# A change to a kernel

A Trainium2 kernel in raw Bass. Each change is traced through the code before it is run; then its result is given, and at the end why.

## The inputs

From the reference program:

~~~python
D_MODEL = 2048
BATCH = 1
SEQ = 1024
DEPTH = 2
DEC_BATCH = 8
DEC_SEQ = 1
PAST_LEN = 8192
PAGE_SIZE = 128
N_A_LAYERS = DEPTH // 2
N_B_LAYERS = DEPTH - N_A_LAYERS
LRU_WIDTH = D_MODEL
LRU_BLOCKS = 8
LRU_BLOCK_W = LRU_WIDTH // LRU_BLOCKS
CONV_W = 4
LRU_C = 8.0
HEAD_DIM = 64
N_Q_HEADS = D_MODEL // HEAD_DIM
N_KV_HEADS = 8
GROUP = N_Q_HEADS // N_KV_HEADS
ATT_WIDTH = N_Q_HEADS * HEAD_DIM
KV_WIDTH = N_KV_HEADS * HEAD_DIM
WINDOW = 128
BLOCK = WINDOW
N_BUCKETS = 32
MAX_DISTANCE = 128
RMS_EPS = 1e-6
NEG_INF = -1e30
kernel_name = "yoco_rglru_swa_sink_decoder_step"
_drawn_inputs = setup_inputs
def setup_inputs(seed: int = 0) -> dict:
    key = jax.random.key(seed)
    ks = jax.random.split(key, 32)
    def nrm(k, shape, scale):
        return jax.random.normal(k, shape, jnp.float32) * scale
    win_rows = min(WINDOW, PAST_LEN)
    u = jax.random.uniform(ks[10], (N_A_LAYERS, LRU_WIDTH), jnp.float32, 0.9, 0.999)
    s = u ** (1.0 / LRU_C)
    a_lambda = jnp.log(s) - jnp.log1p(-s)
    return {
        "x_prompt": nrm(ks[0], (BATCH, SEQ, D_MODEL), 1.0),
        "x_sample": nrm(ks[1], (DEC_BATCH, DEC_SEQ, D_MODEL), 1.0),
        "state_conv": nrm(ks[2], (N_A_LAYERS, DEC_BATCH, CONV_W - 1, LRU_WIDTH), 1.0),
        "state_h": nrm(ks[3], (N_A_LAYERS, DEC_BATCH, LRU_WIDTH), 0.5),
        "cache_k": nrm(ks[4], (DEC_BATCH, win_rows, N_KV_HEADS, HEAD_DIM), 1.0),
        "cache_v": nrm(ks[5], (DEC_BATCH, win_rows, N_KV_HEADS, HEAD_DIM), 1.0),
        "a_norm_pre": 1.0 + nrm(ks[6], (N_A_LAYERS, D_MODEL), 0.05),
        "a_norm_post": 1.0 + nrm(ks[7], (N_A_LAYERS, D_MODEL), 0.05),
        "a_w_in": nrm(ks[8], (N_A_LAYERS, D_MODEL, 2 * LRU_WIDTH), D_MODEL ** -0.5),
        "a_conv_w": nrm(ks[9], (N_A_LAYERS, CONV_W, LRU_WIDTH), CONV_W ** -0.5),
        "a_conv_b": nrm(ks[11], (N_A_LAYERS, LRU_WIDTH), 0.02),
        "a_w_r": nrm(ks[12], (N_A_LAYERS, LRU_BLOCKS, LRU_BLOCK_W, LRU_BLOCK_W), LRU_BLOCK_W ** -0.5),
        "a_b_r": nrm(ks[13], (N_A_LAYERS, LRU_WIDTH), 0.02),
        "a_w_i": nrm(ks[14], (N_A_LAYERS, LRU_BLOCKS, LRU_BLOCK_W, LRU_BLOCK_W), LRU_BLOCK_W ** -0.5),
        "a_b_i": nrm(ks[15], (N_A_LAYERS, LRU_WIDTH), 0.02),
        "a_lambda": a_lambda,
        "a_w_out": nrm(ks[16], (N_A_LAYERS, LRU_WIDTH, D_MODEL), LRU_WIDTH ** -0.5),
        "kv_norm": 1.0 + nrm(ks[17], (D_MODEL,), 0.05),
        "w_kv": nrm(ks[18], (D_MODEL, 2 * KV_WIDTH), D_MODEL ** -0.5),
        "b_norm_pre": 1.0 + nrm(ks[19], (N_B_LAYERS, D_MODEL), 0.05),
        "b_norm_post": 1.0 + nrm(ks[20], (N_B_LAYERS, D_MODEL), 0.05),
        "b_w_qg": nrm(ks[21], (N_B_LAYERS, D_MODEL, 2 * ATT_WIDTH), D_MODEL ** -0.5),
        "b_sinks": nrm(ks[22], (N_B_LAYERS, N_Q_HEADS), 1.0),
        "b_w_out": nrm(ks[23], (N_B_LAYERS, ATT_WIDTH, D_MODEL), ATT_WIDTH ** -0.5),
        "rel_bias_table": nrm(ks[24], (N_BUCKETS, N_Q_HEADS), 0.5),
    }
def setup_inputs(seed=0):
    import zlib
    import numpy as np
    out = dict(_drawn_inputs(seed))
    spreads = {}
    factors = {'a_b_r': 8.0, 'a_b_i': 7.35, 'b_sinks': 7.483}
    for name, (base, spread) in spreads.items():
        noise = np.random.default_rng([zlib.crc32(name.encode()), seed]).standard_normal(out[name].shape)
        drawn = base * np.exp(spread * noise) if base else spread * noise
        out[name] = __import__('jax').numpy.asarray(drawn.astype(out[name].dtype))
    for name, factor in factors.items():
        out[name] = (out[name] * factor).astype(out[name].dtype)
    return out
~~~

## The kernel

This version passes the check below. Parts that the changes do not touch are left out, as marked.

~~~python
from contextlib import ExitStack
import concourse.bass as bass
import concourse.mybir as mybir
import numpy as np
F32 = mybir.dt.float32
F32R = mybir.dt.float32r
ALU = mybir.AluOpType
ACT = mybir.ActivationFunctionType
AXX = mybir.AxisListType.X
P = 128
D = 2048
SEQ = 1024
# ... lines 13 to 19 left out
BLK = 128
NBLK = SEQ // BLK
HD = 64
NH = D // HD
# ... lines 24 to 29 left out
NEG = -1e30
BW = 3 * BLK
# ... lines 32 to 39 left out
def bucket_one_hot():
# ... lines 41 to 44 left out
    b = np.where(n < exact, n, np.minimum(large, NBUCKET - 1))
    row = np.zeros((NBUCKET + 1, BW), np.float32)
    row[NBUCKET, :BW] = NEG
    for j in range(BLK, 2 * BLK):
        row[b[2 * BLK - 1 - j], j] = 1.0
        row[NBUCKET, j] = 0.0
# ... lines 51 to 55 left out
def program(nc, t, ctx):
    def sb(name, shape, dt=F32, where=ctx):
        return where.enter_context(nc.sbuf_tensor(name, shape, dt))
    def dram(name, shape):
        return nc.dram_tensor(name, shape, F32, kind="Internal").ap()
    def sem(name):
        return ctx.enter_context(nc.semaphore(name))
# ... lines 63 to 67 left out
    bias_blk = dram("bias_blk", (NH, BLK, 2 * BLK))
# ... lines 69 to 71 left out
    wland = sb("wland", [P, NQ, 2, QK, P], where=z)[:, :, 1]
# ... lines 73 to 75 left out
    keh = sb("keh", [P, SEQ], F32R, where=z)
    kel = sb("kel", [P, SEQ], F32R, where=z)
# ... lines 78 to 89 left out
    ocols = sb("ocols", [P, KT, NOC], where=z)
# ... lines 91 to 93 left out
    nsk = sb("nsk", [P, NH])
    nsks = sb("nsks", [HD, 4])
    z = ExitStack()
    xr = sb("xr", [P, 4, D], where=z)
    with ExitStack() as zp:
        xp = sb("xp", [NROW, D], where=zp)
    dg = sb("dg", [P, 16, P], where=z)
    ohx = sb("ohx", [NBUCKET + 1, BW], where=z)
    tab = sb("tab", [NBUCKET + 1, NH], where=z)
    sxs = sb("sxs", [P, 2, 16], where=z)
    spt = sb("spt", [P, 4, KT], where=z)
    z.close()
    z = ExitStack()
    u = sb("u", [P, 4 + NT], where=z)
    cv = sb("cv", [P, 2, NT], where=z)
    gs = sb("gs", [P, NT], where=z)
    h = sb("h", [P, 2, NT], where=z)
    rc = sb("rc", [P, 2, NT], where=z)
    g1 = u[:, 3:3 + NT]
    csp = sb("csp", [P, 2, 2, 2, TG], F32R, where=z)
    z.close()
    z = ExitStack()
    acc = sb("acc", [P, NT], where=z)
    stg = sb("stg", [P, 4, 2, NT], where=z)
    rows = sb("rows", [NOC, D], where=z)
    z.close()
    z = ExitStack()
    k1 = sb("k1", [P, NT], where=z)
    vn = sb("vn", [P, NBLK, 2, 2, HD], F32R, where=z)
    q = sb("q", [P, 2, NT], where=z)
    qa = sb("qa", [P, 4 * BLK], F32R, where=z)
    qb = sb("qb", [P, 4 * BLK], F32R, where=z)
    gb = sb("gb", [P, NT], where=z)
    bb = sb("bb", [P, 2, 2, 2 * BLK], where=z)
    pp = sb("pp", [P, 2, 2, 2 * BLK], where=z)
    pt = sb("pt", [P, 2, 2 * BLK], F32R, where=z)
# ... lines 130 to 136 stand in the diff
    z.close()
    fin = stg[:, 2:4].rearrange("p a b n -> p (a b n)")
    kcv = k1[:, 0:SEQ].rearrange("p (b n) -> p b n", n=P)
    kst = raw[:, 0:2].rearrange("p a b c -> p (a b) c")
    sp_, spT = kvo[0:HD, 0, :], kvo[:, 1, 0:HD]
    qzd = qz[:].rearrange("p (b s) -> p b s", s=72)
    ps = ctx.enter_context(nc.psum_tensor("ps", [P, 8, 512], F32))
    SETS = (0, 3)
    OC_BANKS = (2, 5, 6, 7)
    FIRST = [(c, kq) for pair in ((0, 1), (2,), (3,)) for c in ((1, 0, 2) if pair == (3,) else (0, 2, 1)) for kq in pair]
    FIRST_BANK = (0, 3, 6)
    FIRST_DONE = [max(n for n, (c, _) in enumerate(FIRST) if c == m) + 1 for m in range(3)]
    X0, X1 = 6, 7
    S = {n: sem(n) for n in (
        "held const_in par_in tab_in x_in0 x_in1 x_in2 x_in3 x_turned par_mm par_turned x_squared x_squared2 w_gain0 x_hi x_lo w_gain x_sum xt_out "
        "dve_step act_step bias_mm bias_sb bias_out blk_out root_in root_done diag diag_mm rstd_ready tab_ready raw0 "
        "raw1 raw2 raw3 w_gained w_hi w_split w_used psum_read ri_done r_read i_read i_turned cv_ready conv_hi conv_lo "
        "gs_ready gt_ready w_ready root y_ready y_out0 y_out1 o_sq o_out0 o_out1 acc_ready norm_mm land_in0 land_in1 "
        "land_in2 land_in3 stage_hi stage_used x1_ready x1_scaled x1_back x1_sum x1_sq x1_out0 x1_out1 x1_out2 x1_out3 "
        "oc_ready oc_turned oc_sb state_out s_done s_read negm p_exp p_ready p_turned pt_ready o_done o_read b_in0 "
        "b_in1 v_turned v_hi v_lo kv_ready pt_lo o_low kv_out yb_out0 yb_out1 fin_ready fin_turned fin_sb last_sq fin_out0 "
        "fin_out1 fin_out2 fin_out3 ys_out smp_k_in smp_v_in smp_b_in smp_q smp_pe smp_act smp_dve ones_ready b_used w_hi2 x1_hi x1_lo x1_acc ke_hi ke_lo q_head q_hi q_lo").split()}
    LAND = [S[f"land_in{i}"] for i in range(NQ)]
    RAW = [S[f"raw{i}"] for i in range(NQ)]
    G1_SLOTS = (2, 3, 2, 3)
    CREDIT = NQ
    Q_O1 = 16 * A_ITERS
    Q_O1B = Q_O1 + 64
# ... lines 165 to 190 left out
    class Chain:
# ... lines 192 to 198 left out
        def link(self, op):
            self.step(op)
            self.wait()
# ... lines 202 to 213 left out
    SLOT = [[25, 26, 28, 29, 30, 33, 34, 35], [36, 37, 38, 42, 43, 44, 45, 46],
# ... lines 215 to 217 left out
    NBC = len(B_CHUNKS)
    block = ctx.enter_context(nc.Block())
    @block.sync
    def _(sp):
# ... lines 222 to 228 left out
        sp.dma_start(nsk[:], bass.AP(t["b_sinks"].tensor, 0, [[0, P], [1, NH]])).then_inc(S["tab_in"], 16)
# ... lines 230 to 244 left out
        def chunk(w, col, base, order=range(NQ)):
            for j, kq in enumerate(order):
                quarter(j, w[:, kq * QK:(kq + 1) * QK, bass.ds(col, P)], base + j - NQ)
# ... lines 248 to 295 left out
        def group(i, first):
            for c, (what, j) in enumerate(B_CHUNKS):
                if what == "q":
                    sp.wait_ge(S["b_used"], i * 4 + j + 1)
                    sp.dma_start(bb[:, j % 2, :, :], bias_blk[bass.ds(i * 8 + j * 2, 2)].rearrange("h q k -> q h k"))\
                        .then_inc(S[f"b_in{j % 2}"], 16)
                if c == 5:
                    if not first:
                        sp.wait_ge(S["smp_dve"], i * 3 - 2)
                    for r0, n, j0 in ((1, P - 1, BLK), (0, 1, 2 * BLK - 1)):
# ... lines 306 to 341 left out
        for n in range(KT, 2 * KT):
            sp.wait_ge(S["fin_sb"], n + 3)
            sp.dma_start(yp[n - KT, :, RA // BLK:NBLK, :], stg[:, n % 2, n // 2 % 2, 0:SEQ - RA].rearrange("p (b c) -> p b c", c=P))\
# ... lines 345 to 353 left out
    def _(pool):
        pool.sem_inc(S["w_split"], CREDIT)
        pool.memset(ones[:], 1.0).then_inc(S["ones_ready"], 1)
        def split(slot, loads, free, count, gain, k0, also=None, gained=None, scaled=None):
# ... lines 358 to 364 left out
            hi, lo, w = wsp[:, slot, 0], wsp[:, slot, 1], raw[:, slot]
            if gain is None:
                pool.tensor_copy(hi, w).then_inc(S["w_hi"], 1)
                hold(pool, S["w_hi"], count)
                pool.tensor_tensor(lo, w, hi.bitcast(F32), ALU.subtract).then_inc(S["w_split"], 1)
# ... lines 370 to 378 left out
            pool.tensor_tensor(lo, w, hi.bitcast(F32), ALU.subtract).then_inc(S["w_split"], 1)
# ... lines 380 to 386 left out
        def block_splits(i, first):
            n = i * A_SPLITS
            for c in range(3):
                for j in range(NQ):
                    if first and c == 0:
                        first_gain(j)
                        hi, lo, w = wsp[:, j, 0], wsp[:, j, 1], raw[:, j]
                        pool.tensor_copy(hi, w).then_inc(S["w_hi"], 1)
                        hold(pool, S["w_hi"], j + 1)
                        pool.tensor_tensor(lo, w, hi.bitcast(F32), ALU.subtract).then_inc(S["w_split"], 1)
# ... lines 397 to 423 left out
        def group(i, chunks):
            for c in chunks:
                for j in range(NQ):
                    n = i * 40 + (c * NQ + j + 1)
                    hold(pool, RAW[j], (i * NBC + (c + 1 + loads[j])) * 16)
                    hi, lo, w = wsp[:, j, 0], wsp[:, j, 1], wland[:, j]
# ... lines 430 to 438 left out
                    pool.tensor_tensor(lo, w, hi.bitcast(F32), ALU.subtract).then_inc(S["w_split"], 1)
# ... lines 440 to 448 left out
    def _(pe):
# ... lines 450 to 489 left out
        def gemm(c, w0, which, ready, parts=None, slots=range(NQ), order=range(NQ),
                 scored=None, cols=A_COLS):
# ... lines 492 to 518 left out
        def gates(i, g, m):
# ... lines 520 to 523 left out
            for gate in range(2):
                pe.wait_ge(S["r_read" if gate == 0 else "i_read"], i * 6 + g * 2 + m + 1)
                for k in range(2):
                    for n, (wh, xh) in enumerate(((0, 0), (0, 1), (1, 0))):
                        col = k * 256 + m * P
                        w = wsp[:, gate, wh].rearrange("p a b -> p (a b)")[:, col:col + P]
# ... lines 530 to 636 left out
        def scores(i, j, b):
            n, c = i * 32 + j * NBLK + b, SLOT[j][b] // 8
# ... lines 639 to 645 left out
            lo, ring = max(b - 1, 0) * BLK, slice(b % 4 * BLK, b % 4 * BLK + BLK)
            for hf, queries in enumerate((qa, qb)):
                for n, ke in enumerate((keh, kel)):
                    op = pe.matmul(ps[:, bank + hf, (BLK if b == 0 else 0):2 * BLK], queries[:, ring], ke[:, lo:(b + 1) * BLK],
                                   start=(n == 0), stop=(n == 1))
            op.then_inc(S["s_done"], 1)
        def turn(i, j, b):
            n = i * 32 + j * NBLK + b
# ... lines 654 to 658 left out
            for hf in range(2):
                for kt in range(1 if b == 0 else 0, 2):
                    op = pe.transpose(ps[:, X0, (hf * 2 + kt) * P:(hf * 2 + kt + 1) * P],
                                      pp[:, b % 2, hf, kt * P:(kt + 1) * P], ident[:])
            op.then_inc(S["p_turned"], 1)
        def mix(i, j, b):
            n = i * 32 + j * NBLK + b
            pe.wait_ge(S["pt_lo"], n + 2)
            pe.wait_ge(S["o_read"], n + 1)
            first = 1 if b == 0 else 0
            for kt in range(first, 2):
                v = vn[:, b - 1 + kt, j // 2].rearrange("p v d -> p (v d)")
                for part, p in enumerate((pt[:, :, :], ptl[:, :, :])):
                    op = pe.matmul(ps[:, X1, 0:2 * BLK], v, p[:, :, kt * P:(kt + 1) * P],
                                   start=(kt == first and part == 0), stop=(kt == 1 and part == 1))
            op.then_inc(S["o_done"], 1)
        def turn_kv(i):
# ... lines 676 to 678 left out
            for b in range(NBLK):
                op = pe.transpose(ps[:, X0 + b // 4, (b % 4) * P:(b % 4 + 1) * P], gb[:, b * BLK:(b + 1) * BLK], ident[:])
            pe.transpose(ps[0:NB, 3, 0:P], gb[:, SEQ:NT], ident[:])
            pe.transpose(ps[:, 3, P:2 * P], k1[:, SEQ - BLK:SEQ], ident[:])
# ... lines 683 to 685 left out
            pe.wait_ge(S["o_read"], i * 32 + 33)
            pe.wait_ge(S["pt_lo"], i * 32 + 33)
            pe.wait_ge(S["smp_k_in"], i * 32 + 32)
            for b in range(NB):
                op = pe.transpose(ps[:, X0 + b // 4, (b % 4) * P:(b % 4 + 1) * P], kcv[:, b, :], ident[:])
            op.then_inc(S["smp_pe"], 1)
        def sample_scores(i):
            pe.wait_ge(S["smp_q"], i * 4 + 4)
            pe.wait_ge(S["smp_act"], i * 4 + 2)
            for b in range(NB):
                op = pe.matmul(ps[0:HD, X0, 0:P], qz[:, b * HD:(b + 1) * HD], kst[:, b, :], start=(b == 0), stop=(b == NB - 1))
            op.then_inc(S["smp_pe"], 1)
        def sample_probs(i):
            hold(pe, S["smp_dve"], i * 3 + 2)
            pe.transpose(ps[:, X0, P:P + HD], sp_, ident[0:HD, 0:HD]).then_inc(S["smp_pe"], 1)
        def sample_mix(i):
            pe.wait_ge(S["smp_act"], i * 4 + 4)
            pe.wait_ge(S["smp_v_in"], i * 32 + 32)
            for b in range(NB):
                op = pe.matmul(ps[:, X1, b * NB:(b + 1) * NB], kcv[:, b, :], spT[:, b * NB:(b + 1) * NB], start=True, stop=True)
            op.then_inc(S["smp_pe"], 1)
        def body(i, first):
            parts = [{} for _ in range(NBC)]
            def at(slot, f):
                parts[slot // 8].setdefault(slot % 8, []).append(f)
            at(2 * 8 + 2, lambda: turn_kv(i))
            at(9 * 8 + 3, lambda: sample_turn(i))
            at(9 * 8 + 5, lambda: sample_scores(i))
# ... lines 714 to 726 stand in the diff
                    continue
                scored = None
                if 3 <= c - 1 <= 8:
                    scored = i * 32 + sum(s < c * 8 for at_j in SLOT for s in at_j) + 1
                if c == 3:
                    pe.wait_ge(S["kv_ready"], i + 1)
                gemm(i * NBC + c + C_B, i * 40 + c * NQ + W_B, c % 2, None, parts[c], scored=scored, cols=B_COLS)
            sample_mix(i)
        for i in range(B_ITERS):
            body(i, i == 0)
        def final_turn(k, n):
            b0, slot = SETS[n % 2] + 1, fin[:, (k % 6) * RA:(k % 6 + 1) * RA]
            pe.wait_ge(S["fin_ready"], n + 1)
            pe.wait_ge(S["fin_sb"], n + 1)
            blocks = RA // BLK if n < KT else NBLK - RA // BLK
            for b in range(blocks):
                op = pe.transpose(ps[:, b0 + b // 4, (b % 4) * P:(b % 4 + 1) * P], slot[:, b * BLK:(b + 1) * BLK], ident[:])
            if n >= KT:
                op = pe.transpose(ps[0:NB, b0 + 1, 0:P], slot[:, RB - NB:RB], ident[:])
            op.then_inc(S["fin_turned"], 1)
        def samples_read():
            pe.wait_ge(S["smp_act"], 4 * B_ITERS)
            pe.wait_ge(S["smp_dve"], 3 * B_ITERS)
        first_chunks(C_O2, W_O2, KT, samples_read)
        out_chunk(3 + C_O2, 3 * NQ + W_O2, 1, HEAD)
        with pe.Fori(2, O_ITERS) as i:
            for m in range(2):
                out_chunk(i * 2 + m + C_O2, i * 8 + m * NQ + W_O2, m, HEAD)
# ... lines 755 to 768 left out
    def _(act):
# ... lines 770 to 803 left out
        def x_square(n):
            w = P if n < 8 else NB
            xt = xr[0:w, n % 4, :]
            act.activation(xt, xt, ACT.Square, accum_out=sxs[0:w, 0, n:n + 1]).then_inc(S["x_squared"], 1)
        def gain(i, c, j):
# ... lines 809 to 811 left out
            for k in range(QK):
                w = raw[:, slot, k, :]
                op = act.activation(w, w, ACT.Copy, scale=prm[:, j * QK + k, R_GPRE:R_GPRE + 1])
# ... lines 815 to 836 left out
        act.activation(spt[:, 1, :], spt[:, 0, :], ACT.Exp, scale=-1.0).then_inc(S["root_done"], 1)
        act.wait_ge(S["bias_out"], 16)
        act.dma_start(bias_blk[:, :, :], bass.AP(bias_row.tensor, BLK - 1, [[BW, NH], [-1, BLK], [1, 2 * BLK]]))\
# ... lines 840 to 842 left out
        def gate_tanh(src, n, which, cols=A_COLS):
            for g, (at, w) in enumerate(cols):
                act.wait_ge(S["gs_ready"], n * GROUPS + g + 1)
                act.activation(ps[:, SETS[which] + g, 0:w], src[:, at:at + w], ACT.Tanh, scale=0.5)\
# ... lines 847 to 853 left out
        def recurrent(i, last):
# ... lines 855 to 869 left out
            for g in range(GROUPS):
                for m in range(2):
# ... lines 872 to 875 left out
                    act.activation(hm, ps[:, X0, 0:TG], ACT.Tanh, bias=hbr[:, bass.ds(k, 1)], scale=0.5).then_inc(S["r_read"], 1)
                    hold(act, S["ri_done"], u0 + 3)
                    act.activation(ps[:, X1, 0:TG], ps[:, X1, 0:TG], ACT.Tanh, bias=hbi[:, bass.ds(k, 1)], scale=0.5)\
                        .then_inc(S["i_turned"], 1)
                    hold(act, S["r_read"], i * 6 + g * 2 + m + 2)
                    own.step(act.activation(rc[:, m, grp(g)], hm, ACT.Exp, bias=nsp4[:, bass.ds(k, 1)], scale=nsp4[:, bass.ds(k, 1)]))
                    hold(act, S["act_step"], i * A_STEPS + own.n)
                    own.step(act.activation(hm, hm, ACT.Tanh, bias=sp2[:, bass.ds(k, 1)], scale=sp2[:, bass.ds(k, 1)]))
# ... lines 884 to 942 left out
        def first_pass(c_base, done, lo):
            with act.Fori(lo, O_ITERS - 1) as i:
# ... lines 945 to 1019 left out
        sk = t["sample_k"].rearrange("b o h d -> (b o) (h d)")
        sv = t["sample_v"].rearrange("b o h d -> (b o) (h d)")
        def keys_values(i):
# ... lines 1023 to 1031 left out
            col = bass.ds(i * P, P)
            act.dma_start(pk[:, col], kvo[:, 1, :]).then_inc(S["kv_out"], 16)
            act.dma_start(pv[:, col], kvo[:, 0, :]).then_inc(S["kv_out"], 16)
            act.dma_start(sk[:, col], ol[HD:HD + NB, P:2 * P]).then_inc(S["kv_out"], 16)
            act.dma_start(sv[:, col], ol[HD:HD + NB, 0:P]).then_inc(S["kv_out"], 16)
        def key_high(i, e):
            if e == 0:
                act.wait_ge(S["psum_read"], i * NBC + C_B + 3)
                act.wait_ge(S["w_split"], W_B + NQ + CREDIT)
            else:
                hold(act, S["s_done"], i * 32 + 16)
            for half in range(2):
                op = act.activation(keh[half * HD:half * HD + HD, :], k1[e * HD:e * HD + HD, 0:SEQ], ACT.Copy)
            op.then_inc(S["ke_hi"], 1)
        def query_high(i, j, p):
            cols, ring = slice(p * 256, p * 256 + 256), slice(p % 2 * 256, p % 2 * 256 + 256)
            scored = i * 32 + j * NBLK + 2 * p - 2
            if p == 0:
                act.wait_ge(S["q_head"], i * 4 + (j + 1))
            if p == 1:
                act.wait_ge(S["psum_read"], i * NBC + Q_CHUNK[j] + C_B + 3)
            if scored > 0:
                act.wait_ge(S["s_done"], scored)
            act.activation(qa[0:HD, ring], q[0:HD, j % 2, cols], ACT.Copy)
            act.activation(qb[HD:P, ring], q[HD:P, j % 2, cols], ACT.Copy).then_inc(S["q_hi"], 1)
        def exps(i, j, b):
            n = i * 32 + j * NBLK + b
            lo = BLK if b == 0 else 0
# ... lines 1060 to 1069 stand in the diff
            act.wait_ge(S["p_turned"], n + 1)
            if b == 0:
                act.activation(pt[:, :, BLK:2 * BLK], ps[:, X0, :].rearrange("p (h c) -> p h c", h=2)[:, :, BLK:2 * BLK], ACT.Copy)\
                    .then_inc(S["pt_ready"], 1)
            else:
                act.activation(pt[:, :, :].rearrange("p h c -> p (h c)"), ps[:, X0, :], ACT.Copy).then_inc(S["pt_ready"], 1)
        def output_low(i, j, b):
            act.wait_ge(S["o_done"], i * 32 + j * NBLK + b + 1)
            act.activation(ol[0:HD, :], ps[HD:P, X1, 0:2 * BLK], ACT.Copy).then_inc(S["o_low"], 1)
        def store_y(i, j):
            act.wait_ge(S["y_ready"], i * 4 + j + 1 + 2 * A_ITERS)
            act.dma_start(y_t[bass.ds(i * 4 + j, 1), :, 0:SEQ].rearrange("o p n -> (o p) n"), q[:, j % 2, 0:SEQ])\
                .then_inc(S[f"yb_out{j % 2}"], 16)
        ck = t["cache_k"].rearrange("b r h d -> r b (h d)")
        cv_ = t["cache_v"].rearrange("b r h d -> r b (h d)")
        skn = t["sample_k"].rearrange("b o h d -> o b (h d)")
        svn = t["sample_v"].rearrange("b o h d -> o b (h d)")
        def sample_keys(i):
            act.wait_ge(S["s_read"], i * 32 + 33)
            act.dma_start(kcv, ck[:, :, bass.ds(i * P, P)]).then_inc(S["smp_k_in"], 16)
        def sample_new_key(i):
            act.wait_ge(S["smp_k_in"], i * 32 + 16)
            act.wait_ge(S["kv_out"], i * 64 + 128)
            act.dma_start(kcv[0:1, :, :], skn[:, :, bass.ds(i * P, P)]).then_inc(S["smp_k_in"], 16)
        def sample_turned(i):
            act.wait_ge(S["smp_pe"], i * 4 + 1)
            act.dma_start(kcv, cv_[:, :, bass.ds(i * P, P)]).then_inc(S["smp_v_in"], 16)
            for n in range(2):
# ... lines 1098 to 1102 left out
        def sample_exp(i):
            act.wait_ge(S["smp_dve"], i * 3 + 1)
            act.activation(sx[:, 3:4], sx[:, 2:3], ACT.Exp)
            act.activation(sp_, sp_, ACT.Exp, bias=sx[:, 1:2], accum_out=sx[:, 4:5]).then_inc(S["smp_act"], 1)
# ... lines 1107 to 1109 left out
        def attention(i, last):
            todo = [(9, 0, lambda: key_high(i, 0)), (16, 0, lambda: keys_values(i)), (47, 1.9, lambda: key_high(i, 1))]
            for j in range(4):
                for p in range(4):
                    at, key = (SLOT[j][p * 2 - 2], 1.5) if p else (ASK[j][0], min(ASK[j][1], 1.5))
                    todo.append((at, key, lambda j=j, p=p: query_high(i, j, p)))
            todo += [(72, 0, lambda: sample_keys(i)), (73, 1, lambda: sample_new_key(i)), (75, 1, lambda: sample_turned(i)),
                     (77, 0.5, lambda: sample_new_value(i)), (77, 1, lambda: sample_exp(i)), (79, 1, lambda: sample_probs(i))]
            for j in range(4):
                for b in range(NBLK):
                    at = SLOT[j][b]
                    todo.append((at + 3, 0.5, lambda j=j, b=b: output_low(i, j, b)))
                    todo.append((at + 2, 1, lambda j=j, b=b: turned(i, j, b)))
                    todo.append((at, 2, lambda j=j, b=b: exps(i, j, b)))
                g = G_CHUNK[j]
                todo.append((g * 8 + (9.7 if g == 8 else 8), 3 if g >= 8 else 1.4, lambda j=j, g=g: gate_tanh(gb, i * 4 + j + 2 * A_ITERS, g % 2, B_COLS)))
                if not last or j < 2:
                    todo.append((g * 8 + 12, 0, lambda j=j: store_y(i, j)))
            if last:
                for kq, at in enumerate((79.5, 81, 83)):
                    todo.append((at, 4, lambda kq=kq: restage(128, SEQ, (kq,))))
                todo.append((85, 4, lambda: restage(128, SEQ, (3,), 2)))
                todo.append((85, 5, lambda: last_tiles(i)))
            for _, _, f in sorted(todo, key=lambda x: x[:2]):
# ... lines 1134 to 1141 left out
        def final_out(k, n):
# ... lines 1143 to 1149 left out
            act.dma_start(yp[k, :, 0:RA // BLK, :], yn.rearrange("p (b c) -> p b c", c=P)).then_inc(S[f"fin_out{s}"], 16)
# ... lines 1151 to 1189 left out
    def _(dve):
        own = Chain(dve, S["dve_step"])
# ... lines 1192 to 1202 left out
        def x_square(n):
            xt = xr[:, n % 4, :]
            dve.tensor_tensor_reduce(xt, xt, xt, 1.0, 0.0, ALU.mult, ALU.add, sxs[:, 0, n:n + 1]).then_inc(S["x_squared2"], 1)
# ... lines 1206 to 1211 left out
        own.link(dve.tensor_scalar(nsks[:], nsks[:], -1.0, None, ALU.mult))
        dve.tensor_scalar(nsk[:], nsk[:], -1.0, None, ALU.mult).then_inc(S["tab_ready"], 1)
# ... lines 1214 to 1222 left out
        def mean_eps(out, in_):
            return dve.tensor_scalar(out, in_, 1.0 / D, EPS, ALU.mult, ALU.add)
# ... lines 1225 to 1230 left out
        own.link(dve.tensor_scalar(spt[:, 2, :], lam, -1.0, None, ALU.mult))
        dve.tensor_tensor(spt[:, 0, :], lam, spt[:, 2, :], ALU.max).then_inc(S["root_in"], 1)
        dve.wait_ge(S["root_done"], 2)
        own.step(dve.reciprocal(sxs[:, 1, 0:8], sxs[:, 1, 0:8]))
        own.link(dve.reciprocal(sxs[0:NB, 1, 8:9], sxs[0:NB, 1, 8:9]))
# ... lines 1236 to 1242 left out
        own.link(dve.tensor_scalar(spt[:, 2, :], spt[:, 2, :], 0.0, 2.0, ALU.max, ALU.mult))
        dve.wait_ge(S["root_done"], 3)
        e_, s_, s2_ = spt[:, 1, :], spt[:, 0, :], spt[:, 3, :]
        own.link(dve.tensor_scalar(s_, e_, 2.0, None, ALU.add))
        own.link(dve.reciprocal(s_, s_))
        own.link(dve.tensor_tensor(s_, s_, e_, ALU.mult))
        own.link(dve.tensor_tensor(s2_, s_, s_, ALU.mult))
        own.link(dve.tensor_scalar(sp2[:], s2_, 1.0 / 17.0, 1.0 / 15.0, ALU.mult, ALU.add))
        for n in (13, 11, 9, 7, 5, 3, 1):
            own.link(dve.tensor_tensor(sp2[:], sp2[:], s2_, ALU.mult))
            own.link(dve.tensor_scalar(sp2[:], sp2[:], 1.0 / n, None, ALU.add))
        own.link(dve.scalar_tensor_tensor(out=sp2[:], in0=sp2[:], scalar=4.0, in1=s_, op0=ALU.mult, op1=ALU.mult))
        own.link(dve.tensor_tensor(sp2[:], sp2[:], spt[:, 2, :], ALU.add))
# ... lines 1256 to 1262 left out
        own.link(dve.memset(u[:, 0:4], 0.0))
        def evac(c, dst, which, scale=None, head=None, last=None, cols=A_COLS):
            chunk_done(dve, c)
            for g, (at, w) in enumerate(cols):
                src = ps[:, SETS[which] + g, 0:w]
                if scale is None:
                    op = dve.tensor_tensor(dst[:, at:at + w], src, rstd[:, at:at + w], ALU.mult)
                else:
                    op = dve.scalar_tensor_tensor(out=dst[:, at:at + w], in0=src, scalar=scale, in1=rstd[:, at:at + w],
# ... lines 1272 to 1278 left out
        def silu(n, dst, which, cols=A_COLS):
            for g, (at, w) in enumerate(cols):
                dve.wait_ge(S["gt_ready"], n * GROUPS + g + 1)
                op = dve.scalar_tensor_tensor(out=dst[:, at:at + w], in0=ps[:, SETS[which] + g, 0:w], scalar=1.0,
                                              in1=dst[:, at:at + w], op0=ALU.add, op1=ALU.mult)
# ... lines 1284 to 1286 left out
        def restage(before, cols, quarters, tiles=QK):
# ... lines 1288 to 1292 left out
        def recurrent(i, last):
            own = Chain(dve, S["dve_step"], base, A_STEPS, i)
            for m in range(2):
                k, c = i * 2 + m, i * 4 + m
                def col(r, w=1, k=k):
# ... lines 1298 to 1305 left out
                own.link(dve.tensor_scalar(v, u[:, 3:3 + NT], col(R_CW + 3), col(R_CB), ALU.mult, ALU.add))
                for tap in (2, 1, 0):
                    own.link(dve.scalar_tensor_tensor(out=v[:, 0:SEQ], in0=u[:, tap:tap + SEQ], scalar=col(R_CW + tap),
                                                      in1=v[:, 0:SEQ], op0=ALU.mult, op1=ALU.add))
                    op = dve.scalar_tensor_tensor(out=v[:, SEQ:NT], in0=col(R_SC, 3 * NB).rearrange("p (b w) -> p b w", w=3)[:, :, tap],
                                                  scalar=col(R_CW + tap), in1=v[:, SEQ:NT], op0=ALU.mult, op1=ALU.add)
                    if tap:
                        own.link(op)
# ... lines 1314 to 1316 left out
                if m == 0:
                    k2 = bass.ds(i * 2, 2)
                    dve.tensor_tensor(rc[:, :, :], land[:, k2, 0, :], land[:, k2, 1, :], ALU.add).then_inc(S["x_sum"], 1)
# ... lines 1320 to 1328 left out
            for g in range(GROUPS):
                for m in range(2):
# ... lines 1331 to 1333 left out
                    dve.scalar_tensor_tensor(out=cv[:, m, grp(g)], in0=ps[:, X1, 0:TG], scalar=1.0, in1=cv[:, m, grp(g)],
                                             op0=ALU.add, op1=ALU.mult).then_inc(S["i_read"], 1)
# ... lines 1336 to 1343 left out
            own.link(dve.scalar_tensor_tensor(out=h[:, :, :], in0=rc[:, :, :], scalar=1.0, in1=h[:, :, :], op0=ALU.add, op1=ALU.mult))
# ... lines 1345 to 1349 left out
            for m in range(2):
                k = i * 2 + m
                h0 = prm[:, bass.ds(k, 1), R_SH:R_SH + NB].rearrange("p o n -> p (o n)")
                own.link(dve.tensor_tensor(rc[:, m, SEQ:NT], rc[:, m, SEQ:NT], h0, ALU.mult))
                own.step(dve.tensor_tensor(h[:, m, SEQ:NT], cv[:, m, SEQ:NT], rc[:, m, SEQ:NT], ALU.add))
                own.link(dve.tensor_tensor_scan(h[:, m, 0:SEQ], rc[:, m, 0:SEQ], cv[:, m, 0:SEQ], 0.0, ALU.mult, ALU.add))
# ... lines 1356 to 1372 left out
        def clear_acc():
            own.link(dve.memset(acc[:], 0.0))
        def add_squares(c_base, done, c, slot, cols):
# ... lines 1376 to 1378 left out
            dve.tensor_tensor(acc[:, at:at + w], acc[:, at:at + w], stg[:, slot, 1, at:at + w], ALU.add).then_inc(S["o_sq"], 1)
# ... lines 1380 to 1385 left out
        def inverse_root(summed, done, places):
# ... lines 1387 to 1389 left out
            for n, (out, _) in enumerate(places):
                dve.wait_ge(S["root_done"], 1 + done + n + 1)
                op = dve.reciprocal(out, out)
            return op
        own = Chain(dve, S["dve_step"], base)
# ... lines 1395 to 1401 left out
        def x1_tile(k, n):
# ... lines 1403 to 1409 left out
            if n < KT:
                own.link(dve.tensor_tensor(ps[:, 1:3, 0:HALF], halves(o), ps[:, X0:X0 + 2, 0:HALF], ALU.mult))
                dve.scalar_tensor_tensor(out=halves(x1), in0=ps[:, 1:3, 0:HALF], scalar=prm[:, k, R_GPOST:R_GPOST + 1], in1=halves(x),
                                         op0=ALU.mult, op1=ALU.add).then_inc(S["x1_ready"], 1)
            else:
                own.link(dve.tensor_tensor(ps[:, 4, 0:w], o, ps[:, 3, 0:w], ALU.mult))
                dve.scalar_tensor_tensor(out=x1, in0=ps[:, 4, 0:w], scalar=prm[:, k, R_GPOST:R_GPOST + 1], in1=x,
                                         op0=ALU.mult, op1=ALU.add).then_inc(S["x1_ready"], 1)
        def x1_low(k, n):
# ... lines 1419 to 1428 left out
            else:
                dve.wait_ge(S["x1_acc"], k)
                op = dve.tensor_tensor(total if k < KT - 1 else halves(acc[:, 0:RA]), sq, total, ALU.add)
            op.then_inc(S["x1_acc"], 1)
        for m in range(KT):
            add_squares(C_O1, 0, m + KT, m % 2, TAIL)
            if m == 0:
                own.link(inverse_root((S["norm_mm"], 1), 2, [(ps[:, X0 + g, 0:HALF], ps[:, X0 + g, 0:HALF]) for g in range(2)]))
# ... lines 1437 to 1441 left out
            for k in range(KT):
                if X1_AT[k] == m + 1:
                    x1_tile(k, k)
                    if k:
                        x1_low(k - 1, k - 1)
            if m == X1_AT[KT - 1] - 1:
                x1_low(KT - 1, KT - 1)
                dve.wait_ge(S["x1_acc"], KT)
                dve.sem_inc(S["acc_ready"], 1)
        dve.wait_ge(S["o_sq"], 2 * KT + 2)
        dve.sem_inc(S["acc_ready"], 1)
        own.link(inverse_root((S["norm_mm"], 3), 6, [(ps[:, 3, 0:RB], ps[:, 3, 0:RB])]))
        for k in range(KT):
            x1_tile(k, k + KT)
            if k:
                x1_low(k - 1, k - 1 + KT)
        x1_low(KT - 1, 2 * KT - 1)
        inverse_root((S["x1_sum"], KT), 7, [(rstd[:, RA:NT], ps[:, X1, 0:RB])]).then_inc(S["rstd_ready"], 1)
        dve.wait_ge(S["rstd_ready"], 3)
        for s in range(4):
            dve.wait_ge(S[f"x1_out{s}"], 144)
        dve.sem_inc(S["b_used"], 2)
        def softmax_in(i, j, b, own):
            n = i * 32 + j * NBLK + b
            lo = BLK if b == 0 else 0
            bank = SETS[(SLOT[j][b] // 8 + 1) % 2]
            if b == 0:
                hold(dve, S[f"b_in{j % 2}"], i * 32 + 16 * (j // 2) + 16)
# ... lines 1470 to 1491 stand in the diff
            dve.wait_ge(S["o_low"], n + 1)
            for hf in range(2):
                op = dve.tensor_tensor(q[hf * HD:hf * HD + HD, j % 2, b * BLK:(b + 1) * BLK],
                                       ps[0:HD, X1, hf * BLK:(hf + 1) * BLK], ol[0:HD, hf * BLK:(hf + 1) * BLK], ALU.add)
            op.then_inc(S["o_read"], 1)
        def probs_lo(i, j, b):
            dve.wait_ge(S["pt_ready"], i * 32 + j * NBLK + b + 2)
            lo = BLK if b == 0 else 0
            dve.tensor_tensor(ptl[:, :, lo:2 * BLK], ps[:, X0, :].rearrange("p (h c) -> p h c", h=2)[:, :, lo:2 * BLK],
                              pt[:, :, lo:2 * BLK].bitcast(F32), ALU.subtract).then_inc(S["pt_lo"], 1)
        def values_lo(i):
            dve.wait_ge(S["v_hi"], i + 1)
            for n in range(2):
                v = vn[:, n * 4:n * 4 + 4]
                op = dve.tensor_tensor(v[:, :, :, 1, :], ps[:, X0 + n, :].rearrange("p (b e d) -> p b e d", e=2, d=HD),
                                       v[:, :, :, 0, :].bitcast(F32), ALU.subtract)
            op.then_inc(S["v_lo"], 1)
        def key_low(i, e):
            dve.wait_ge(S["ke_hi"], i * 2 + (e + 1))
            rows_e = slice(e * HD, e * HD + HD)
            for half in range(2):
                op = dve.tensor_tensor(kel[half * HD:half * HD + HD, :], k1[rows_e, 0:SEQ], keh[rows_e, :].bitcast(F32), ALU.subtract)
            op.then_inc(S["ke_lo"], 1)
        def query_low(i, j, p):
            cols, ring = slice(p * 256, p * 256 + 256), slice(p % 2 * 256, p % 2 * 256 + 256)
            dve.wait_ge(S["q_hi"], i * 16 + (j * 4 + p + 1))
            dve.tensor_tensor(qa[HD:P, ring], q[0:HD, j % 2, cols], qa[0:HD, ring].bitcast(F32), ALU.subtract)
            dve.tensor_tensor(qb[0:HD, ring], q[HD:P, j % 2, cols], qb[HD:P, ring].bitcast(F32), ALU.subtract).then_inc(S["q_lo"], 1)
        def chunk_out(i, c):
# ... lines 1521 to 1526 left out
            elif what == "q":
                dve.wait_ge(S[f"yb_out{j % 2}"], i * 32 + 16 * (j // 2) + 16)
                evac(cc, q[:, j % 2, :], c % 2, scale=0.125, head=S["q_head"], last=S["psum_read"], cols=B_COLS)
                dve.wait_ge(S["psum_read"], cc + 3)
                rows_e = slice((j // 2) * HD, (j // 2 + 1) * HD)
                for hf in range(2):
                    col = j * 2 + hf
                    op = dve.tensor_copy(qzd[rows_e, :, col:col + 1].rearrange("p b o -> p (b o)"), q[hf * HD:hf * HD + HD, j % 2, SEQ:NT])
# ... lines 1535 to 1537 left out
        def gate_out(i, c, step, own):
# ... lines 1539 to 1541 left out
            else:
                dve.wait_ge(S["psum_read"], i * NBC + c + C_B + 3)
                own.step(dve.tensor_copy(gsm[:, bass.ds(i * 4 + j, 1), :].rearrange("p o n -> p (o n)"), gb[:, SEQ:NT]))
                dve.wait_ge(S["o_read"], i * 32 + j * NBLK + NBLK + 1)
# ... lines 1546 to 1548 left out
        def sample_max(i, own):
# ... lines 1550 to 1552 left out
            own.link(dve.tensor_tensor_reduce(sp_, ps[0:HD, X0, 0:P], sbias[:], 1.0, NEG, ALU.add, ALU.max, sx[:, 0:1]))
            sk = nsks[:, bass.ds(i, 1)]
            own.link(dve.scalar_tensor_tensor(out=sx[:, 1:2], in0=sx[:, 0:1], scalar=-1.0, in1=sk, op0=ALU.mult, op1=ALU.min))
            dve.tensor_tensor(sx[:, 2:3], sx[:, 1:2], sk, ALU.subtract).then_inc(S["smp_dve"], 1)
        def sample_scale(i, own):
            dve.wait_ge(S["smp_act"], i * 4 + 3)
            own.link(dve.tensor_tensor(sx[:, 5:6], sx[:, 3:4], sx[:, 4:5], ALU.add))
            own.link(dve.reciprocal(sx[:, 5:6], sx[:, 5:6]))
            dve.tensor_scalar(sp_, sp_, sx[:, 5:6], None, ALU.mult).then_inc(S["smp_dve"], 1)
        def sample_out(i):
            dve.wait_ge(S["smp_pe"], i * 4 + 4)
            for e in range(2):
                for hf in range(2):
                    op = dve.tensor_copy(qs[hf * HD:hf * HD + HD, bass.ds(i * 4 + 2 * e, 2), 0, :],
                                         ps[e * HD:e * HD + HD, X1, 0:HD].rearrange("p (b e j v) -> p e v j b", e=2, j=2, v=2)[:, e, hf])
            op.then_inc(S["smp_dve"], 1)
        own.link(dve.memset(qz[:], 0.0))
        base = own.end()
        def attention(i, own, last):
            todo = [(c * 8 + 9, 1.4, lambda c=c: chunk_out(i, c)) if c == 8 else (c * 8 + 8, 0, lambda c=c: chunk_out(i, c)) for c in range(NBC)]
            todo.append((2 * 8 + 3, 0, lambda: values_lo(i)))
            todo += [(10, 0, lambda: key_low(i, 0)), (48, 5, lambda: key_low(i, 1))]
            todo += [(SLOT[j][p * 2 - 2], 4, lambda j=j, p=p: query_low(i, j, p)) for j in range(4) for p in (1, 2, 3)]
            todo += [(*ASK[j], lambda j=j: query_low(i, j, 0)) for j in range(4)]
            todo += [(77, 5, lambda: sample_max(i, own)), (78, 5, lambda: sample_scale(i, own)), (82, 5, lambda: sample_out(i))]
            for c in G_CHUNK:
                late, key = (1, 1.5) if c == 8 else (0, 1.5 if c == 9 else 0.5)
                todo.append((c * 8 + 9 + late, key, lambda c=c: gate_out(i, c, 0, own)))
                todo.append((c * 8 + 10 + late, 1.5, lambda c=c: gate_out(i, c, 1, own)))
            for j in range(4):
                for b in range(NBLK):
# ... lines 1584 to 1591 stand in the diff
                    todo.append((at, 6, lambda kq=kq: y_stage(kq, own)))
                todo.append((82, 5.5, lambda: sample_gate(slice(12, 16), own)))
                todo.append((85, 6, lambda: y_stage(3, own)))
            for _, _, f in sorted(todo, key=lambda x: x[:2]):
                f()
        def sample_gate(tiles, own):
            own.wait()
            dve.wait_ge(S["smp_dve"], 3 * (tiles.stop // 4))
            own.link(dve.scalar_tensor_tensor(out=qs[:, tiles, 0, :], in0=qs[:, tiles, 0, :], scalar=0.5, in1=gsm[:, tiles, :],
                                              op0=ALU.mult, op1=ALU.mult))
        def y_stage(kq, own):
            k4 = slice(kq * QK, kq * QK + QK)
            dve.wait_ge(S["stage_hi"], KT + kq * QK + 1)
            own.link(dve.tensor_copy(xsp[:, k4, 0, SEQ:NT], qs[:, k4, 0, :]))
            own.step(dve.tensor_tensor(xsp[:, k4, 1, SEQ:NT], qs[:, k4, 0, :], xsp[:, k4, 0, SEQ:NT].bitcast(F32), ALU.subtract))
            for n in range(QK):
                k = kq * QK + n
                y = land[:, k, 1, 0:SEQ] if k < KT - 2 else q[:, k % 2, 0:SEQ]
                dve.wait_ge(S["stage_hi"], KT + k + 1)
                dve.tensor_tensor(xsp[:, k, 1, 0:SEQ], y, xsp[:, k, 0, 0:SEQ].bitcast(F32), ALU.subtract).then_inc(S["stage_used"], 1)
        B_STEPS = 4 + 32 * 2 + 4
        for i in range(B_ITERS - 1):
            own = Chain(dve, S["dve_step"], base + B_STEPS * i)
            attention(i, own, False)
            assert own.n == B_STEPS
        own = Chain(dve, S["dve_step"], base + B_STEPS * (B_ITERS - 1))
        attention(B_ITERS - 1, own, True)
        clear_acc()
        def final(k, n, at, w, landed):
# ... lines 1621 to 1624 left out
            own.link(dve.tensor_tensor(slot, land[:, k, 0, 0:w], rstd[:, at:at + w], ALU.mult))
            dve.scalar_tensor_tensor(out=slot, in0=slot, scalar=prm[:, k, R_BPOST:R_BPOST + 1], in1=land[:, k, 1, 0:w],
                                     op0=ALU.mult, op1=ALU.add).then_inc(S["fin_ready"], 1)
# ... lines 1628 to 1644 left out
_OUTS = [("y_prompt", (1, SEQ, D)), ("y_sample", (NB, 1, D)), ("prompt_conv", (1, 1, 3, D)), ("prompt_h", (1, 1, D)),
         ("prompt_k", (1, BLK, NKV, HD)), ("prompt_v", (1, BLK, NKV, HD)), ("sample_conv", (1, NB, 3, D)),
# ... lines 1647 to 1656 left out
    for name, shape in _OUTS:
# ... lines 1658 to 1661 left out
~~~

## The check

Each version is built for the chip and then run in the instruction-level simulator with its race detector on. The run must end, and the outputs must be finite and agree with the reference within bounds. A version can fail by a data race, a semaphore race, a deadlock, NaN or inf, wrong values, a read of memory that it has not written, or a refusal by the build. The simulator fills memory that was never written with NaN and refuses most reads of bytes that still belong to an earlier tile.

## Change 1, to the kernel above

~~~diff
--- before.py
+++ after.py
@@ -130,7 +130,7 @@
     ptl = sb("ptl", [P, 2, 2 * BLK], F32R, where=z)
     kvo = sb("kvo", [P, 2, P], where=z)
     ol = sb("ol", [P, 2 * BLK], where=z)
-    mx = sb("mx", [P, 6, 2], where=z)
+    mx = sb("mx", [P, 2, 6, 2], where=z)
     qz = sb("qz", [P, NB * 72], where=z)
     sbias = sb("sbias", [HD, P], where=z)
     sx = sb("sx", [HD, 6], where=z)
@@ -714,13 +714,13 @@
             at(9 * 8 + 7, lambda: sample_probs(i))
             for j in range(4):
                 for b in range(NBLK):
-                    at(SLOT[j][b] + 3, lambda j=j, b=b: mix(i, j, b))
-            for j in range(4):
-                for b in range(NBLK):
                     at(SLOT[j][b] + 2, lambda j=j, b=b: turn(i, j, b))
             for j in range(4):
                 for b in range(NBLK):
                     at(SLOT[j][b], lambda j=j, b=b: scores(i, j, b))
+            for j in range(4):
+                for b in range(NBLK):
+                    at(SLOT[j][b] + 3, lambda j=j, b=b: mix(i, j, b))
             for c in range(NBC):
                 if c == 0 and first:
                     opening()
@@ -1060,10 +1060,10 @@
             act.wait_ge(S["negm"], n + 1)
             for hf in range(2):
                 col = i * 8 + j * 2 + hf
-                act.activation(mx[:, 3, hf:hf + 1], nsk[:, col:col + 1], ACT.Exp, bias=mx[:, 1, hf:hf + 1], scale=-1.0)
+                act.activation(mx[:, b % 2, 3, hf:hf + 1], nsk[:, col:col + 1], ACT.Exp, bias=mx[:, b % 2, 1, hf:hf + 1], scale=-1.0)
             for hf in range(2):
                 s = pp[:, b % 2, hf, lo:2 * BLK]
-                op = act.activation(s, s, ACT.Exp, bias=mx[:, 1, hf:hf + 1], accum_out=mx[:, 4, hf:hf + 1])
+                op = act.activation(s, s, ACT.Exp, bias=mx[:, b % 2, 1, hf:hf + 1], accum_out=mx[:, b % 2, 4, hf:hf + 1])
             op.then_inc(S["p_exp"], 1)
         def turned(i, j, b):
             n = i * 32 + j * NBLK + b
@@ -1470,22 +1470,22 @@
             hold(dve, S["s_done"], n + 1)
             for hf in range(2):
                 op = dve.tensor_tensor_reduce(pp[:, b % 2, hf, lo:2 * BLK], ps[:, bank + hf, lo:2 * BLK],
-                                              bb[:, j % 2, hf, lo:2 * BLK], 1.0, NEG, ALU.add, ALU.max, mx[:, 0, hf:hf + 1])
+                                              bb[:, j % 2, hf, lo:2 * BLK], 1.0, NEG, ALU.add, ALU.max, mx[:, b % 2, 0, hf:hf + 1])
             op.then_inc(S["s_read"], 1)
             dve.wait_ge(S["s_read"], n + 2)
             sk = nsk[:, bass.ds(i * 8 + j * 2, 2)]
-            dve.scalar_tensor_tensor(out=mx[:, 1, :], in0=mx[:, 0, :], scalar=-1.0, in1=sk, op0=ALU.mult, op1=ALU.min).then_inc(S["negm"], 1)
+            dve.scalar_tensor_tensor(out=mx[:, b % 2, 1, :], in0=mx[:, b % 2, 0, :], scalar=-1.0, in1=sk, op0=ALU.mult, op1=ALU.min).then_inc(S["negm"], 1)
             if b == NBLK - 1:
                 dve.sem_inc(S["b_used"], 1)
         def softmax_out(i, j, b, own):
             n = i * 32 + j * NBLK + b
             lo = BLK if b == 0 else 0
             dve.wait_ge(S["p_exp"], n + 1)
-            own.link(dve.tensor_tensor(mx[:, 5, :], mx[:, 3, :], mx[:, 4, :], ALU.add))
-            own.link(dve.reciprocal(mx[:, 5, :], mx[:, 5, :]))
+            own.link(dve.tensor_tensor(mx[:, b % 2, 5, :], mx[:, b % 2, 3, :], mx[:, b % 2, 4, :], ALU.add))
+            own.link(dve.reciprocal(mx[:, b % 2, 5, :], mx[:, b % 2, 5, :]))
             for hf in range(2):
                 s = pp[:, b % 2, hf, lo:2 * BLK]
-                op = dve.tensor_scalar(s, s, mx[:, 5, hf:hf + 1], None, ALU.mult)
+                op = dve.tensor_scalar(s, s, mx[:, b % 2, 5, hf:hf + 1], None, ALU.mult)
             op.then_inc(S["p_ready"], 1)
         def output(i, j, b):
             n = i * 32 + j * NBLK + b
@@ -1584,8 +1584,8 @@
                     at = SLOT[j][b]
                     todo.append((at + 3, 2.2, lambda j=j, b=b: output(i, j, b)))
                     todo.append((at + 1, 2, lambda j=j, b=b: softmax_out(i, j, b, own)))
-                    todo.append((at + 2, 2.5, lambda j=j, b=b: probs_lo(i, j, b)))
-                    todo.append((at, 3, lambda j=j, b=b: softmax_in(i, j, b, own)))
+                    todo.append((at + 2, 1.95, lambda j=j, b=b: probs_lo(i, j, b)))
+                    todo.append((at, 1.9, lambda j=j, b=b: softmax_in(i, j, b, own)))
             if last:
                 todo.append((78.5, 5, lambda: sample_gate(slice(0, 12), own)))
                 for kq, at in enumerate((79.5, 82, 83)):
~~~

### Trace

1. The diff, hunk by hunk.
 - (a) `mx` becomes `[P, 2, 6, 2]`: 96 bytes per partition instead of 48.
 - (b) PE order inside a slot changes from mix, turn, scores to turn, scores, mix. This touches bank X0, bank X1 and the score banks in `SETS`, and `s_done`, `p_turned`, `o_done`.
 - (c) `exps` indexes `mx` by `b % 2` (rows 1, 3, 4).
 - (d) `softmax_in` and `softmax_out` do the same (rows 0, 1, 3, 4, 5).
 - (e) DVE keys: `probs_lo` moves 2.5 → 1.95 and `softmax_in` 3 → 1.9. The slot order becomes softmax_in(b), probs_lo(b-2), softmax_out(b-1), output(b-3).

2. Hunk (a), operands. The growth is 48 bytes. `mx[:, b % 2, 1, :]` is `[P, 2]`, and `mx[:, b % 2, 1, hf:hf + 1]` is a `[P, 1]` fp32 pointer operand as before. Row 0 is written by the reduce before the `scalar_tensor_tensor` reads it. Row 1 is written before `exps`, rows 3 and 4 by `exps`, row 5 by the add. All use the same `b`, so every read has a writer under the same parity.

3. Hunks (c) and (d): reuse of a `mx` half. Parity alternates across j because NBLK = 8 is even (b=7 uses 1, the next b=0 uses 0). Does softmax_in(2) overwrite row 1 while exps(0) still reads it? Row 0 of SLOT is 25, 26, 28. softmax_out(0) runs on DVE in slot 26 after `dve.wait_ge(S["p_exp"], n + 1)`, and softmax_in(2) comes in slot 28. Ordered. Does exps(2) overwrite rows 3 and 4 before softmax_out(0) reads them? exps(2) waits `negm` 3. DVE raises that after softmax_out(0)'s `own.link`, which waits for the add. Neighbours b and b-1 sit in different halves, which the new order needs, since softmax_in(b) now precedes softmax_out(b-1).

4. Hunk (e): `pp[:, b % 2]`. softmax_in(b) overwrites the half that turn(b-2) reads. Formerly probs_lo(b-2) ran first in the slot, and its `pt_ready` wait implied `p_turned`. That cover is gone. Middle trip: b=4 in slot 30, turn(2) at 28+2 = 30. PE issues turn(2), then scores(4), whose last matmul raises `s_done`; softmax_in(4) has `hold(dve, S["s_done"], n + 1)`. The Trainium skill's TensorE page states that matmuls start and complete in program order, and a transpose is a matmul. So `s_done` 5 implies turn(2) has read `pp[:, 0]`. Head boundary: j=1 b=0 is in slot 36, turn(j=0, b=6) at 34+2 = 36, issued first. b=1 is in slot 37, turn(7) at 37, the same. With a gap: b=5 in 33, turn(3) in 31. In every case at(b-2)+2 ≤ at(b), and ties go to turn because its loop stands ahead of that of scores.

5. Hunk (b): `pt` and `ptl`. mix(b-3) reads them and turned(b-2) overwrites `pt`. Before, mix preceded turn on PE, so `p_turned` covered this; now it does not. Question: does ACT write `pt` while mix still reads it? On ACT, output_low(b-3) has key 0.5 at at+3, ahead of turned(b-2) with key 1 at at+2. It waits `o_done` for that very mix. Slot 31: output_low(2), then turned(3). As at(b+1)+2 ≥ at(b)+3, this holds throughout. `ptl` is written after `pt_ready` of the same block, hence later still.

6. X0 and X1. turn(b-2) overwrites X0, which probs_lo(b-3) reads. mix(b-3) used to wait `pt_lo` n+2 on PE ahead of that turn. turn's own waits lie in left-out lines 654 to 658. The printed counts carry one initial credit on `pt_lo` (mix waits n+2 for block n; the end waits 33), which fits a turn wait of n+1 but does not prove it. No printed line shows a fault. X1: mix waits `o_read` n+1 itself, so it is unaffected.

7. Score banks. scores now comes before mix; did it borrow mix's waits? Those are `pt_lo` and `o_read`, which concern X0, `pt` and X1; scores touches `qa`, `qb`, keys and `SETS` banks. The gemm's `scored` count is in `s_read`, which softmax_in now raises earlier. Gate reads of a `SETS` bank: gate_out keys are 0.5 or 1.5, still below 1.9.

8. Deadlock in slot s. DVE softmax_in(b) waits scores(b). PE before it has turn(b-2), needing `p_ready`(b-2) from DVE slot s-1 or earlier. Then probs_lo(b-2) waits turned(b-2), which follows output_low(b-3), which waits mix(b-3). mix(b-3) needs `pt_lo`(b-3) and output(b-4), both from earlier DVE slots. softmax_out(b-1) waits exps(b-1), an earlier slot. output(b-3) then follows `o_low`. No cycle. First trips b=0 in 25 and b=1 in 26 have only softmax_in and softmax_out. At the end, sample_turn in slot 75 follows the last mix: `sample_keys` in slot 72 waits `s_read` for all blocks ahead of any later exps on ACT, so the last score slot is at most 71 or 72 and its mix precedes slot 75's.

9. Query and key feeds. query_low(j, p) sits at SLOT[j][2p-2] key 4, and block 2p is at least two slots later, so softmax_in at 1.9 still follows it. key_low(1) at (48, 5) had to precede the old softmax_in of j=2 at key 3, so that block is in slot 49 or later. query_low p=0 stands at `ASK[j]`, whose values are left out; only a tie in SLOT[j][0] with a key between 1.9 and 3 would stall, and no printed line shows one.

10. Counts. `b_used` rises after `s_read` n+2, so `bb` is read. `own` steps occur only in softmax_out, the gates and the samples; their mutual order and the `B_STEPS` total are unchanged. `p_exp` and `negm` have one in-order producer each.

11. Weighing. The riskiest new access is softmax_in(b) writing `pp[:, b % 2]` over turn(b-2)'s source. It is closed by the PE order, turn ahead of scores, with `hold(dve, S["s_done"], n + 1)`. The lost mix-before-turn order is closed by `output_low`'s `o_done` wait. What remains is the hidden waits of turn and the hidden `ASK`. The forecast is a pass.

Verdict before the run: it passes the check (chance of passing: 84 in 100).

### Result

The version passed the check.

## Why change 1 passed

A near version failed with a data race:

~~~text
RaceCondition: Single-core race (core 0)
WRITE(mx) without proper synchronization with prior op READ(mx) which is DVE instruction #744, but this WRITE is only synchronized with DVE instructions through #743.
Prior Instruction I-21621 : DVE TensorScalarPtr wait:S[s_read]>=2 out=[dt.float32@mx_set+2:[[12, 128], [1, 2]]] in=[dt.float32@mx_set:[[12, 128], [1, 2]], -1, dt.float32@nsk_set:[[32, 128], [1, 2]]] op0=AluOpType.mult reverse0=False op1=AluOpType.min reverse1=False apply_transpose=False is_tensor_scalar_addr=False is_scalar_tensor_tensor=True is_tensor_tensor_scan=False negate_second_output=False  update:S[negm]++1
[cut]
~~~

From that version to this one:

~~~diff
--- before.py
+++ after.py
@@ -131,5 +131,5 @@
     kvo = sb("kvo", [P, 2, P], where=z)
     ol = sb("ol", [P, 2 * BLK], where=z)
-    mx = sb("mx", [P, 6, 2], where=z)
+    mx = sb("mx", [P, 2, 6, 2], where=z)
     qz = sb("qz", [P, NB * 72], where=z)
     sbias = sb("sbias", [HD, P], where=z)
@@ -1061,8 +1061,8 @@
             for hf in range(2):
                 col = i * 8 + j * 2 + hf
-                act.activation(mx[:, 3, hf:hf + 1], nsk[:, col:col + 1], ACT.Exp, bias=mx[:, 1, hf:hf + 1], scale=-1.0)
+                act.activation(mx[:, b % 2, 3, hf:hf + 1], nsk[:, col:col + 1], ACT.Exp, bias=mx[:, b % 2, 1, hf:hf + 1], scale=-1.0)
             for hf in range(2):
                 s = pp[:, b % 2, hf, lo:2 * BLK]
-                op = act.activation(s, s, ACT.Exp, bias=mx[:, 1, hf:hf + 1], accum_out=mx[:, 4, hf:hf + 1])
+                op = act.activation(s, s, ACT.Exp, bias=mx[:, b % 2, 1, hf:hf + 1], accum_out=mx[:, b % 2, 4, hf:hf + 1])
             op.then_inc(S["p_exp"], 1)
         def turned(i, j, b):
@@ -1471,9 +1471,9 @@
             for hf in range(2):
                 op = dve.tensor_tensor_reduce(pp[:, b % 2, hf, lo:2 * BLK], ps[:, bank + hf, lo:2 * BLK],
-                                              bb[:, j % 2, hf, lo:2 * BLK], 1.0, NEG, ALU.add, ALU.max, mx[:, 0, hf:hf + 1])
+                                              bb[:, j % 2, hf, lo:2 * BLK], 1.0, NEG, ALU.add, ALU.max, mx[:, b % 2, 0, hf:hf + 1])
             op.then_inc(S["s_read"], 1)
             dve.wait_ge(S["s_read"], n + 2)
             sk = nsk[:, bass.ds(i * 8 + j * 2, 2)]
-            dve.scalar_tensor_tensor(out=mx[:, 1, :], in0=mx[:, 0, :], scalar=-1.0, in1=sk, op0=ALU.mult, op1=ALU.min).then_inc(S["negm"], 1)
+            dve.scalar_tensor_tensor(out=mx[:, b % 2, 1, :], in0=mx[:, b % 2, 0, :], scalar=-1.0, in1=sk, op0=ALU.mult, op1=ALU.min).then_inc(S["negm"], 1)
             if b == NBLK - 1:
                 dve.sem_inc(S["b_used"], 1)
@@ -1482,9 +1482,9 @@
             lo = BLK if b == 0 else 0
             dve.wait_ge(S["p_exp"], n + 1)
-            own.link(dve.tensor_tensor(mx[:, 5, :], mx[:, 3, :], mx[:, 4, :], ALU.add))
-            own.link(dve.reciprocal(mx[:, 5, :], mx[:, 5, :]))
+            own.link(dve.tensor_tensor(mx[:, b % 2, 5, :], mx[:, b % 2, 3, :], mx[:, b % 2, 4, :], ALU.add))
+            own.link(dve.reciprocal(mx[:, b % 2, 5, :], mx[:, b % 2, 5, :]))
             for hf in range(2):
                 s = pp[:, b % 2, hf, lo:2 * BLK]
-                op = dve.tensor_scalar(s, s, mx[:, 5, hf:hf + 1], None, ALU.mult)
+                op = dve.tensor_scalar(s, s, mx[:, b % 2, 5, hf:hf + 1], None, ALU.mult)
             op.then_inc(S["p_ready"], 1)
         def output(i, j, b):
~~~

The weakest place is the statistics buffer. `softmax_in` at key 1.9 now runs for block b before `softmax_out` (key 2) of block b-1 wherever the two blocks stand in adjacent slots, such as 25 and 26, so there the wait on `p_exp` no longer stands between two successive `softmax_in` calls.

The near version has the same order with one `mx` set. Its message names a read of `mx` by the `scalar_tensor_tensor` that waits `s_read>=2`, block 0 of the first group. It reads row 0 (`mx_set`, stride 12) and raises `negm`. The later write is not printed; likely it is block 1's `tensor_tensor_reduce`, since only that instruction writes row 0. It was ordered only through #743, one short of the reader, because nothing on DVE had waited for `negm`.

Here `mx[:, b % 2, 0, hf:hf + 1]` puts block 1 in the other half. The first half returns at block 2, after `softmax_out` of block 0 has passed `dve.wait_ge(S["p_exp"], n + 1)`; `exps` raises that only after its own wait on `negm`. The same chain frees row 1, which `exps` reads. In the kernel before the change that chain already separated every pair of neighbours.

The rule comes from the message: for two DVE instructions such as these, a write must be synchronized with the prior read, even on one engine.

On a chip. No chip run of this version is shown, and a pass in the simulator leaves that open.

The trace in hindsight. Step 3 decided it: neighbours use different halves, "which the new order needs". It tested row 1 but did not name the row 0 read that the near run reports; the same `p_exp` wait covers it.

Step 4, "probs_lo(b-2) ran first in the slot": false. By the old keys 2, 2.2, 2.5 and 3 it ran third of the four, ahead of `softmax_in`.

Step 8, "at most 71 or 72 and its mix precedes slot 75's": false for 72. That block's mix would stand in slot 75 too, where `at` lists `sample_turn` first, and `sample_turn` waits `o_read` for the last block. Only 71 or earlier gives the order claimed; the change leaves `sample_turn` ahead of mix in a shared slot, as before.

Step 10, "own steps occur only in softmax_out, the gates and the samples": false. `y_stage` also calls `own.link` and `own.step`; the moved entries still carry no steps.

Steps 6, 8 and 9 rested on left-out lines: the waits of `turn`, the rest of `SLOT`, and `ASK`. The pass settles those doubts for the simulator only.

To carry over. When a software pipeline is reordered so that the next block's first stage precedes this block's last, list every small scratch buffer both touch and find the wait that frees each one. If that wait moved behind the write and no other wait ahead of the write covers the read, the buffer needs a new order there, such as a wait ahead of the write or, as here, a second copy, indexed the same way in all its readers and writers.
